# A change to a kernel

A Trainium2 kernel in Tile. Each change is traced through the code before it is run; then its result is given, and at the end why.

## The inputs

From the reference program:

~~~python
D_MODEL = 1024
BATCH = 1
SEQ = 2048
DEPTH = 1
D_MIX = D_MODEL
GLA_WIDTH = D_MIX // 2
GLA_HEADS = 4
GLA_DK = GLA_WIDTH // 2 // GLA_HEADS
GLA_DV = GLA_WIDTH // GLA_HEADS
GLA_RANK = 16
GLA_TAU = 16.0
GLA_CHUNK = 64
DSA_WIDTH = D_MIX - GLA_WIDTH
DSA_HEADS = 8
DSA_DH = DSA_WIDTH // DSA_HEADS
DSA_PATTERN = ((128, 1), (512, 4), (2048, 16))
DSA_BLOCK = 128
REL_BUCKETS = 32
REL_MAX_DIST = 2048
D_FF = 4 * D_MODEL
EPS = 1e-6
NEG = -1e30
IN_SPLITS = (
    GLA_HEADS * GLA_DK,
    GLA_HEADS * GLA_DK,
    GLA_WIDTH,
    GLA_WIDTH,
    GLA_RANK,
    DSA_WIDTH,
    DSA_WIDTH,
    DSA_WIDTH,
)
D_IN = sum(IN_SPLITS)
kernel_name = "hymba_gla_dilated_swa_block"
_drawn_inputs = setup_inputs
def setup_inputs(seed: int = 0) -> dict:
    key = jax.random.key(seed)
    ks = jax.random.split(key, 16)
    f32 = jnp.float32
    nrm = lambda k, shape, scale: jax.random.normal(k, shape, f32) * scale
    return {
        "x": jax.random.normal(ks[0], (BATCH, SEQ, D_MODEL), f32),
        "attn_norm_g": 1.0 + nrm(ks[1], (DEPTH, D_MODEL), 0.02),
        "w_in": nrm(ks[2], (DEPTH, D_MODEL, D_IN), D_MODEL ** -0.5),
        "gla_gate_w2": nrm(ks[3], (DEPTH, GLA_RANK, GLA_HEADS * GLA_DK), GLA_RANK ** -0.5),
        "gla_gate_b": nrm(ks[4], (DEPTH, GLA_HEADS * GLA_DK), 0.1),
        "gla_norm_g": 1.0 + nrm(ks[5], (DEPTH, GLA_WIDTH), 0.02),
        "rel_bias": nrm(ks[6], (REL_BUCKETS, DSA_HEADS), 0.1),
        "w_out": nrm(ks[7], (DEPTH, D_MIX, D_MODEL), D_MIX ** -0.5),
        "mlp_norm_g": 1.0 + nrm(ks[8], (DEPTH, D_MODEL), 0.02),
        "w_ff1": nrm(ks[9], (DEPTH, D_MODEL, D_FF), D_MODEL ** -0.5),
        "w_ff2": nrm(ks[10], (DEPTH, D_FF, D_MODEL), D_FF ** -0.5),
        "final_norm_g": 1.0 + nrm(ks[11], (D_MODEL,), 0.02),
    }
def setup_inputs(seed=0):
    import zlib
    import numpy as np
    out = dict(_drawn_inputs(seed))
    spreads = {}
    factors = {'attn_norm_g': 2.97,
     'gla_gate_b': 3.05,
     'gla_norm_g': 6.558,
     'rel_bias': 6.869,
     'mlp_norm_g': 10.689,
     'final_norm_g': 7.989}
    for name, (base, spread) in spreads.items():
        noise = np.random.default_rng([zlib.crc32(name.encode()), seed]).standard_normal(out[name].shape)
        drawn = base * np.exp(spread * noise) if base else spread * noise
        out[name] = __import__('jax').numpy.asarray(drawn.astype(out[name].dtype))
    for name, factor in factors.items():
        out[name] = (out[name] * factor).astype(out[name].dtype)
    return out
~~~

## The kernel

This version passes the check below. Parts that the changes do not touch are left out, as marked.

~~~python
import math
from contextlib import ExitStack
import numpy as np
import concourse.bass as bass
import concourse.tile as tile
from concourse import mybir
from concourse.masks import make_identity
F32 = mybir.dt.float32
FR = mybir.dt.float32r
I32 = mybir.dt.int32
AF = mybir.ActivationFunctionType
OP = mybir.AluOpType
AX = mybir.AxisListType
S = 2048
D = 1024
NT = S // 128
HT = NT // 2
CH = D // 128
FF = 4096
EPS = 1e-6
BIG = 3e38
NEG = 1e30
GQ, GK, GV, GR, DQ, DK, DV = 0, 256, 512, 1024, 1552, 2064, 2576
DIL = (1, 4, 16)
SLOT = 2112
W1AT = 12
AHEAD, LAG = 2, 2
XG = (6, 7)
XSC = {0: (3,), 1: (4,), 2: (5,), 3: (), 4: (6,)}
TOP = (5,)
OTHER = [7, 9, 10, 11, 12] + [14 * k + n for k in (1, 2, 3) for n in (0, 4, 7, 8, 9)]
G0, GE = 16, 65
RELOAD = (10, 11, 12)
BANKS = {"a": 2, "c": 3, "d": 2, "o": 1}
def emit(tc, a, stop=99):
    nc = tc.nc
    V, A, G, T, SP = nc.vector, nc.scalar, nc.gpsimd, nc.tensor, nc.sync
    es = ExitStack()
    const = es.enter_context(tc.tile_pool(name="const", bufs=1))
    up = es.enter_context(tc.tile_pool(name="up", bufs=1))
    psum = es.enter_context(tc.tile_pool(name="psum", bufs=1, space=bass.MemoryType.PSUM))
    dram = es.enter_context(tc.tile_pool(name="dram", bufs=1, space=bass.MemoryType.DRAM))
    def ps(tag):
        return psum.tile([128, 512], F32, name="ps_" + tag, tag=tag, bufs=BANKS[tag])
    def slot(name, dt=F32, n=SLOT):
        return up.tile([128, SLOT], dt, name=name, tag="u", bufs=25)[:, :n]
    def view(t, shape):
        n = int(np.prod(shape))
        names = "abcd"[:len(shape)]
        return t[:, :n].rearrange(f"p ({' '.join(names)}) -> p {' '.join(names)}", **dict(zip(names, shape)))
    def bcast_row(ap, n):
        return bass.AP(tensor=ap.tensor, offset=ap.offset, ap=[[0, 128], [1, n]])
    def mm3(out, sh, sl, mh, ml, first, last):
        T.matmul(out, sh, mh, start=first, stop=False)
        T.matmul(out, sl, mh, start=False, stop=False)
        T.matmul(out, sh, ml, start=False, stop=last)
    def token_rows(ap, c, row, width=D):
        return bass.AP(tensor=ap.tensor, offset=ap.offset + c * 128 * row,
                       ap=[[row, 16], [16 * row, 8], [1, width]])
    A.preload_act_table_set("natural_log_exp_and_others")
    ident = const.tile([128, 128], F32, name="ident")
    make_identity(nc, ident)
    mhalf = const.tile([128, 4], F32, name="mhalf")
    V.memset(mhalf, -0.5)
    stats = const.tile([128, 96], F32, name="stats")
    stat_at = [0]
    def stat(n=1):
        if stat_at[0] + n > 96:
            stat_at[0] = 0
        s = stats[:, stat_at[0]:stat_at[0] + n]
        stat_at[0] += n
        return s
    def rstd_of(ssq, width, n=1):
        r, r2 = stat(n), stat(n)
        V.tensor_scalar(r, ssq, 1.0 / width, EPS, op0=OP.mult, op1=OP.add)
        G.tensor_tensor(r2, r, mhalf[:, :n], op=OP.pow)
        return r2
    def normed(src, dst, g):
        ss = stat()
        A.activation(dst, src, AF.Square, accum_out=ss)
        r = rstd_of(ss, D)
        V.scalar_tensor_tensor(dst, src, r, g, op0=OP.mult, op1=OP.mult)
    def split_transposed(src, dst, tags="cd"):
        for q in range(2):
            pv = view(ps(tags[q]), (4, 128))
            for k in range(4):
                T.transpose(pv[:, k, :], src[:, (4 * q + k) * 128:(4 * q + k + 1) * 128], ident)
            oh, ol = dst(q)
            A.activation(oh, pv, AF.Copy)
            V.tensor_tensor(ol, pv, oh.bitcast(F32), op=OP.subtract)
    def T_slots(name, n):
        return [[[view(slot(f"{name}{b}{q}{i}", FR), (4, 512)) for i in range(2)] for q in range(2)] for b in range(n)]
    def T_of(m, t):
        return lambda q: [m[t // 4][q][i][:, :, t % 4 * 128:t % 4 * 128 + 128] for i in range(2)]
    def T_at(m, c, b, cols=slice(0, 512)):
        return [m[b][c // 4][i][:, c % 4, cols] for i in range(2)]
    def log_sigmoid(e, p):
        A.activation(e, p, AF.Abs)
        A.activation(e, e, AF.Exp, scale=-1.0)
        A.activation(e, e, AF.Ln, bias=1.0)
        V.scalar_tensor_tensor(e, p, 0.0, e, op0=OP.min, op1=OP.subtract)
    gqD = dram.tile([2, 128, S], F32, name="gqD")
    gkD = dram.tile([2, 128, S], F32, name="gkD")
    gvD = dram.tile([S, 512], F32, name="gvD")
    srD = dram.tile([S, 512], F32, name="srD")
    glD = dram.tile([S, 256], F32, name="glD")
    qD = [dram.tile([2, 128, S], F32, name=f"qD{p}") for p in range(4)]
    kD = [dram.tile([2, 128, S], F32, name=f"kD{p}") for p in range(4)]
    vD = dram.tile([S, 512], F32, name="vD")
    vN = dram.tile([S, 512], F32, name="vN")
    boD = [[dram.tile([S, 132], F32, name=f"boD{p}_{b}") for b in range(2)] for p in range(4)]
    mixD = dram.tile([S, D], F32, name="mixD")
    hD = dram.tile([S, D], F32, name="hD")
    hTD = dram.tile([2, 7, 128, 4, 512], F32, name="hTD")
    actD = dram.tile([7, 2, FF // 256, 128, 512], F32, name="actD")
    tD = dram.tile([2, FF // 256, 128, 512], F32, name="tD")
    rbD = [dram.tile([8, 128, 384], F32, name=f"rbD{d}") for d in range(3)]
# ... lines 118 to 121 left out
    GP = 1056
    xp, bp, acc = slot("xp"), slot("bp"), [slot("acc") for _ in range(3)]
    CX, c11, c12, c21, c22, last = [t[:, GP * q:GP * q + GP] for t in acc for q in range(2)]
    C = [[c11, c12], [c21, c22]]
# ... lines 126 to 128 left out
    def stage():
        stg_at[0] = (stg_at[0] + 1) % 4
        return stg_ring[:, stg_at[0]]
    groups = [("dv", DV, 256), ("gr", GR, 264), ("dq", DQ, 128), ("dk", DK, 128), ("dq", DQ + 256, 128),
              ("dk", DK + 256, 128), ("gq", GQ, 128), ("gk", GK, 128), ("gv", GV, 256)]
    NG = len(groups)
    scales = {"dq": -0.125, "gq": 0.125}
# ... lines 136 to 140 left out
    TF = {j: [slot(f"tb{j}", FR) for _ in range(2)] for j in order}
    TB = {j: [view(t, (4, 512)) for t in TF[j]] for j in order}
    nTD = dram.tile([7, 128, 4, 512], F32, name="nTD")
    def load_w(g, n, k):
        if g < 2 * NG:
            _, c0, w = groups[g % NG]
            SP.dma_start(raws[n][:, k, :, :w], w_in[:, 4 * k:4 * k + 4, c0 + n * w:c0 + n * w + w])
    def prep(at):
# ... lines 149 to 155 left out
        sc = scales.get(kind, 1.0)
        A.activation(hi, src, AF.Copy, scale=sc)
        if sc == 1.0:
            V.tensor_tensor(lo, src, hi.bitcast(F32), op=OP.subtract)
        else:
            V.scalar_tensor_tensor(lo, src, sc, hi.bitcast(F32), op0=OP.mult, op1=OP.subtract)
        if j == 2:
            G.tensor_tensor(a21, a21, a22, op=OP.add)
# ... lines 164 to 175 left out
    def gate(glow, t):
        gT = gTs[t % 2]
        V.memset(gT, 1.0)
        pt = ps("d")
        T.transpose(pt[:16, :128], glow, ident)
        V.tensor_copy(gT[:16], pt[:16, :128])
        pg = ps("d")[:, :256]
        T.matmul(pg, gT, w2b, start=True, stop=True)
        e = stage()[:, :256]
        log_sigmoid(e, pg)
        SP.dma_start(glD[t * 128:t * 128 + 128], e)
    def finish(g, n, k, i):
# ... lines 188 to 190 left out
        if w == 128:
            tk = slice(512 * tb, 512 * tb + 512)
            if kind in ("gq", "gk"):
                A.dma_start((gqD if kind == "gq" else gkD)[n, :, tk], c[:, :512])
                return
            pr = (c0 - (DQ if kind == "dq" else DK)) // 128 + n
            hi = c[:, 512:1024].bitcast(FR)
            A.activation(hi, c[:, :512], AF.Copy)
            V.tensor_tensor(c[:, :512], c[:, :512], hi.bitcast(F32), op=OP.subtract)
            for part in range(2):
                A.dma_start((qD if kind == "dq" else kD)[pr][part, :, tk], c[:, 512 - 512 * part:1024 - 512 * part])
            return
        t = 4 * tb + i
        tk = slice(t * 128, t * 128 + 128)
        s = c[:, i * w:i * w + w]
        if kind == "gr":
# ... lines 207 to 210 left out
            A.activation(sg, sg, AF.Exp)
            V.tensor_tensor(s[:, :m], sg, s[:, :m], op=OP.mult)
            G.tensor_tensor(s[:, :m], s[:, :m], gnB[:, j:j + m], op=OP.mult)
            SP.dma_start(srD[tk, j:j + m], s[:, :m])
            if m < w:
# ... lines 216 to 223 left out
    def product(at, i):
        g, j = jobs[at]
        kind, _, w = groups[g % NG]
        p = ps("acao"[banks[0] % 4])
        banks[0] += 1
        B, W = TB[j], [combs[at % 3][:, q, :, :w] for q in range(2)]
# ... lines 230 to 234 left out
        else:
            p = p[:, :w]
            tk = slice(i * 128, i * 128 + 128)
            for c in range(4):
                mm3(p, B[0][:, c, tk], B[1][:, c, tk], W[0][:, c], W[1][:, c], c == 0, c == 3)
        def rest():
# ... lines 241 to 247 left out
            if j == 1:
                A.activation(ix, q, AF.Copy)
            elif j == 2:
                V.tensor_tensor(i11, q, ix, op=OP.add)
                finish(g, 0, 0, i)
            elif j == 5:
                A.activation(i22, q, AF.Copy)
            elif j == 6:
                V.tensor_tensor(ix, q, ix, op=OP.add)
# ... lines 257 to 260 left out
            elif j == 4:
                A.activation(i21, q, AF.Copy)
            else:
                V.tensor_tensor(ix, q, ix, op=OP.add)
# ... lines 265 to 269 left out
    def bias_rows():
        rb, oh, rbo = xp[:33, :8], view(xp[:33, 8:], (3, 384)), view(xp[:8, 1160:], (2, 384))
        SP.dma_start(rb[:32], a["rel_bias"])
        V.memset(rb[32:33], NEG)
        V.tensor_scalar(rb[:32], rb[:32], -1.0, None, op0=OP.mult)
        SP.dma_start(oh, a["c_onehot"])
        for d in range(3):
            p = ps("o")
            T.matmul(p[:8, :384], rb, oh[:, d], start=True, stop=True)
            o = rbo[:, d % 2]
            V.tensor_copy(o, p[:8, :384])
            SP.dma_start(rbD[d], o[:, None, :].to_broadcast([8, 128, 384]))
    def split(hi, lo, src):
        A.activation(hi, src, AF.Copy)
        V.tensor_tensor(lo, src, hi.bitcast(F32), op=OP.subtract)
    def x_load(t, dst):
        SP.dma_start(dst, token_rows(x2, t, D))
    X = {}
    def x_src(t):
        return (*xs[:6], c22[:, :D], c12[:, :D])[t]
    def x_stat(t):
        ss = stat()
        A.activation(TF[4][0][:, :D], x_src(t), AF.Square, accum_out=ss)
        X[t] = rstd_of(ss, D)
    def x_gain(t):
        if t in XG:
            G.tensor_tensor(x_src(t), x_src(t), gB, op=OP.mult)
    def x_scale(t):
        if t in XG:
            A.activation(xs[t], x_src(t), AF.Copy, scale=X[t])
            return
        for cs in (slice(0, 512), slice(512, D)) if t == 0 else (slice(0, D),):
            V.scalar_tensor_tensor(xs[t][:, cs], x_src(t)[:, cs], X[t], gB[:, cs], op0=OP.mult, op1=OP.mult)
    def transposed(xt):
        out = []
        for q in range(2):
            pv = view(ps("cd"[q]), (4, 128))
            for k in range(4):
                T.transpose(pv[:, k, :], xt[:, (4 * q + k) * 128:(4 * q + k + 1) * 128], ident)
            out.append(pv)
        return out
    def parts(j, i):
        return [v[:, :, i * 128:i * 128 + 128] for v in TB[j]]
    def first_half(t):
# ... lines 314 to 316 left out
        if t < 4:
            split(*parts(1, i), pv[0])
            split(*parts(2, i), pv[1])
            if t == 0:
                x_stat(1)
            A.activation(b11, pv[0], AF.Copy)
            A.activation(b21, pv[1], AF.Copy)
            return
        t1, t2 = [view(xs[t][:, 512 * q:], (4, 128)) for q in range(2)]
        V.tensor_tensor(t1, pv[0], b11, op=OP.subtract)
        V.tensor_tensor(t2, pv[1], t1, op=OP.subtract)
# ... lines 328 to 332 left out
    def last_sums(i):
        split(*parts(7, i), view(xs[i], (4, 128)))
    def second_half():
        b = [view(bp[:, 512 * q:], (4, 128)) for q in range(4)]
        for i in range(4):
# ... lines 338 to 340 left out
            for k in range(2):
# ... lines 342 to 344 left out
                r = rstd_of(ss, D)
                V.scalar_tensor_tensor(xt, xt, r, gB, op0=OP.mult, op1=OP.mult)
            yield
            for k in range(2):
                for q, pv in enumerate(transposed(xp[:, D * k:])):
                    A.activation(b[2 * k + q], pv, AF.Copy)
                yield
            (b11, b21, b12, b22), (t2, t4, t3) = b, [view(xp[:, 512 * q:], (4, 128)) for q in range(3)]
# ... lines 353 to 359 left out
    def reload(j):
        t = (xp, bp)[order.index(j) % 2][:, :2048]
        SP.dma_start(t, nTD[j - 1].rearrange("p c s -> p (c s)"))
        return lambda: split(*[v[:, :2048] for v in TF[j]], t)
# ... lines 364 to 417 left out
                split(*parts(4, i), view(xs[i][:, 512:], (4, 128)))
        for i in range(4):
            last_sums(i)
    prep(6)
    other, back = second_half(), []
    for at in range(5, len(jobs)):
        g = jobs[at][0]
        if at + 2 > 6:
            prep(at + 2)
        if at in (7 * NG - 9, 7 * NG - 8):
            back.append(reload(order[at - 7 * NG + 9]))
        for i in range(4 if groups[g % NG][2] > 128 else 1):
            product(at, i)()
        if g == NG - 1:
            back.pop(0)()
            if at + 2 < 7 * NG:
                back.append(reload(order[at + 2 - 7 * NG + 7]))
        if at in OTHER:
            next(other)
        if at == 7 * (NG + 2):
            bias_rows()
    if stop <= 1:
        es.close()
        return
    def load_head(h):
        pr, hh = divmod(h, 2)
        qs, k1, k2 = slot("qs", FR, S), slot("k1", FR, S), slot("k2", FR, S)
        rows = slice(64 * hh, 64 * hh + 64)
        for dup in range(2):
            half = slice(64 * dup, 64 * dup + 64)
            SP.dma_start(qs[half].bitcast(F32), qD[pr][dup, rows])
            SP.dma_start(k1[half].bitcast(F32), kD[pr][0, rows])
            SP.dma_start(k2[half].bitcast(F32), kD[pr][1, rows])
        return qs, k1, k2
    def load_v(pr, br):
        vt = view(slot("v"), (NT, 130))
        G.memset(vt[:, :, 0:130:129], 1.0)
        v = vt[:, :, 1:129]
        src = vD[:, pr * 128:pr * 128 + 128]
        if br == 0:
            SP.dma_start(v, src.rearrange("(t p) n -> p t n", p=128))
        elif br == 1:
            w = src.rearrange("(b x r i) n -> b x i r n", b=4, r=4, i=8)
            for n in range(NT):
                SP.dma_start(v[:, n], w[n // 4, :, :, n % 4])
        else:
            SP.dma_start(v, vN[:, pr * 128:pr * 128 + 128].rearrange("(p r) n -> p r n", r=16))
        return vt
    nb = [None, None, None]
    def load_bias(d):
        n = 256 if d < 2 else 128
        t = slot(f"nb{d}")
        nb[d] = view(t, (8, n))
        if d == 2:
            nb.append(view(t[:, 1024:], (4, 256)))
        for h in range(8):
            base = rbD[d][h]
            dst = nb[2][:, h] if d == 2 else nb[3][:, h % 4]
            SP.dma_start(dst, bass.AP(tensor=base.tensor, offset=base.offset + 127 + (256 - n),
                                      ap=[[383, 128], [1, n]]))
            if d == 0:
                G.tensor_copy(nb[0][:, h].rearrange("p (w r i) -> p w r i", w=2, r=16),
                              dst.rearrange("p (w i r) -> p w r i", w=2, r=16))
            elif d == 1:
                G.tensor_copy(nb[1][:, h].rearrange("p (w j i) -> p w j i", w=8, j=4),
                              dst.rearrange("p (w i j) -> p w j i", w=8, j=4))
    def q_cols(t, br, n):
        if br == 0:
            return t[:, 128 * n:128 * n + 128]
        if br == 1:
            b, r = divmod(n, 4)
            return t[:, 512 * b + r:512 * b + 512:4]
        return t[:, n::16]
    def windows(br, n):
        step = (1, 4, 1)[br]
        if br == 2:
            return (n, [0]) if n < 15 else (n - 1, [1])
        return (n, [0]) if n < step else (n - step, [0, 1])
    def k_cols(t, br, first):
        if br == 0:
            return t[:, 128 * first:128 * first + 256]
        if br == 1:
            b, r = divmod(first, 4)
            return t.rearrange("p (x r i) -> p r x i", r=4, i=8)[:, r, 16 * b:16 * b + 32, :]
        return t.rearrange("p (x r i) -> p r x i", r=16, i=8)[:, first:first + 2]
    turn = [0]
    ring = {}
    def work(name):
        i = ring.get(name, 0)
        ring[name] = (i + 1) % 4
        return ring[name + "s"][:, i]
    class Unit:
        def __init__(self, b, ns):
            self.b, self.ns = b, ns
            self.blocks = []
        def scores(self):
            br, h = self.b.br, self.b.h
            qs, k1, k2 = self.b.head
            O = self.b.O
            pe = work("pe")
            each = 2 if br < 2 else 1
            for at in range(0, len(self.ns), 2):
                sp = ps("c")
                rest = []
                for e, n in enumerate(self.ns[at:at + 2]):
                    first, used = windows(br, n)
                    q, s = q_cols(qs, br, n), sp[:, 256 * e:256 * e + 256]
                    T.matmul(s, q, k_cols(k1, br, first), start=True, stop=False)
                    yield
                    T.matmul(s, q, k_cols(k2, br, first), start=False, stop=True)
                    w = 128 * len(used)
                    s = s[:, 128 * used[0]:128 * used[0] + w]
                    p = pe[:, 128 * each * (at + e):128 * each * (at + e) + w]
                    rest.append((n, s, p, w, used, first))
                    if e == 0:
                        yield
                for n, s, p, w, used, first in rest:
                    bias = nb[br][:, h, :] if w == 256 or br == 2 else nb[br][:, h, 128:]
                    nm = O[:, n, 130 + h % 2:131 + h % 2]
                    V.tensor_tensor_reduce(p, s, bias, scale=1.0, scalar=BIG, op0=OP.add, op1=OP.min, accum_out=nm)
                    A.activation(p, p, AF.Exp, bias=nm, scale=-1.0)
                    for i, u in enumerate(used):
                        self.blocks.append((p[:, 128 * i:128 * i + 128], n,
                                            first + ((1, 4, 1)[br] if br < 2 else 1) * u, u == used[0], u == used[-1]))
                yield
        def transpose(self):
            pb = ps("d")
            for i, (src, _, _, _, _) in enumerate(self.blocks):
                T.transpose(pb[:, i * 128:i * 128 + 128], src, ident)
                if i < len(self.blocks) - 1:
                    yield
            w = 128 * len(self.blocks)
            self.pt = work("pt")
            turn[0] ^= 1
            if turn[0]:
                A.activation(self.pt[:, :w], pb[:, :w], AF.Copy)
            else:
                V.tensor_copy(self.pt[:, :w], pb[:, :w])
            yield
        def values(self):
            hh = self.b.h % 2
            cols = slice(hh * 65, hh * 65 + 65)
            for i, (_, n, blk, first, last) in enumerate(self.blocks):
                if n % 4 == 0 and first:
                    self.b.opsum = view(ps("o"), (4, 65))
                T.matmul(self.b.opsum[:, n % 4], self.pt[:, i * 128:i * 128 + 128], self.b.v[:, blk, cols],
                         start=first, stop=last)
                if n % 4 == 3 and last:
                    V.tensor_copy(self.b.O[:, n - 3:n + 1, cols], self.b.opsum)
                yield
    class Branch:
        pass
    def store_branch(pr, br, O):
        dst = boD[pr][br - 1]
        if br == 1:
            SP.dma_start(dst.rearrange("(b p r) n -> p b (r n)", b=4, r=4),
                         O.rearrange("p (b r) n -> p b (r n)", b=4))
        else:
            SP.dma_start(dst.rearrange("(p r) n -> p (r n)", r=16), O.rearrange("p r n -> p (r n)"))
    def combine(pr, O1, part):
        X = V if pr == 3 else G
        ts = slice(4 * part, 4 * part + 4)
        u = slot("cmb")
        R = [O1[:, ts]]
        for b in range(2):
            r = view(u[:, 528 * b:], (4, 132))
            SP.dma_start(r, boD[pr][b].rearrange("(t p) n -> p t n", p=128)[:, ts])
            R.append(r)
        acc = view(u[:, 1056:], (4, 2, 64))
        E = view(u[:, 1568:], (3, 4, 2))
        Z = view(u[:, 1592:], (2, 4, 2))
        M = view(u[:, 1608:], (4, 2))
        nm = [r[:, :, 130:132] for r in R]
        den = [r[:, :, 0:130:129] for r in R]
        V.tensor_tensor(M, nm[0], nm[1], op=OP.min)
        V.tensor_tensor(M, M, nm[2], op=OP.min)
        for b in range(3):
            V.tensor_tensor(E[:, b], M, nm[b], op=OP.subtract)
        A.activation(E, E, AF.Exp)
        V.tensor_tensor(Z[:, 0], E[:, 0], den[0], op=OP.mult)
        for b in (1, 2):
            V.tensor_tensor(Z[:, 1], E[:, b], den[b], op=OP.mult)
            V.tensor_tensor(Z[:, 0], Z[:, 0], Z[:, 1], op=OP.add)
        V.reciprocal(Z[:, 1], Z[:, 0])
        for b in range(3):
            V.tensor_tensor(E[:, b], E[:, b], Z[:, 1], op=OP.mult)
        for b in range(3):
            r = R[b][:, :, 1:129].rearrange("p t (h e) -> p t h e", h=2)
            wb = E[:, b].unsqueeze(3).to_broadcast([128, 4, 2, 64])
            if b == 0:
                X.tensor_tensor(acc, r, wb, op=OP.mult)
            else:
                X.tensor_tensor(r, r, wb, op=OP.mult)
                X.tensor_tensor(acc, acc, r, op=OP.add)
        SP.dma_start(mixD[:, 512 + 128 * pr:640 + 128 * pr].rearrange("(t p) n -> p t n", p=128)[:, ts],
                     acc.rearrange("p t h e -> p t (h e)"))
    gst = {}
    def gla_start():
        u = slot("gla")
        gst["AT"] = [view(u[:, 512 * i:], (2, 2, 128)) for i in range(2)]
        gst["SS"] = [view(u[:, 1024 + 256 * i:], (2, 128)) for i in range(2)]
        gst["w"] = [u[:, 1536 + 2 * i:1538 + 2 * i] for i in range(2)]
        gst["ss"] = [u[:, 1540 + 4 * i:1544 + 4 * i] for i in range(2)]
        gst["rT"] = u[:, 1552:1682]
        G.memset(u[:, :1552], 0.0)
        SP.dma_start(gst["rT"], a["c_cum"])
        cm = u[:, 1684:1812].bitcast(I32)
        SP.dma_start(cm, a["c_causal"])
        gst["cm"] = cm
    def gla_tile(t):
        ld, wk = slot("gld"), slot("gwk")
        tk = slice(t * 128, t * 128 + 128)
        gq, gk = view(ld, (2, 128)), view(ld[:, 256:], (2, 128))
        g, gv, sr = ld[:, 512:768], ld[:, 768:1280], ld[:, 1280:1792]
        SP.dma_start(gq, gqD.rearrange("j p s -> p j s")[:, :, tk])
        SP.dma_start(gk, gkD.rearrange("j p s -> p j s")[:, :, tk])
        SP.dma_start(g, glD[tk])
        SP.dma_start(gv, gvD[tk])
        SP.dma_start(sr, srD[tk])
        ep, em = view(wk, (2, 130)), view(wk[:, 260:], (2, 128))
        kn, tt = view(wk[:, 516:], (2, 128)), view(wk[:, 772:], (2, 128))
        o, sq = view(wk[:, 1028:], (4, 128)), view(wk[:, 1540:], (4, 128))
        pb = view(ps("a"), (2, 256))
        for j in range(2):
            T.matmul(pb[:, j, :130], g[:, j * 128:j * 128 + 128], gst["rT"], start=True, stop=True)
        yield
        A.activation(ep, pb[:, :, :130], AF.Exp)
        A.activation(em, pb[:, :, :128], AF.Exp, scale=-1.0)
        V.tensor_tensor(ep[:, :, :128], ep[:, :, :128], gq, op=OP.mult)
        V.tensor_tensor(em, em, gk, op=OP.mult)
        st = gst["SS"][t % 2]
        if t:
            told, ed = gst["T"]
            w = gst["w"][t % 2]
            V.tensor_tensor(w, ed, ep[:, :, 128], op=OP.mult)
            for j in range(2):
                V.tensor_scalar(st[:, j], told[:, j], w[:, j:j + 1], None, op0=OP.mult)
        yield
        at = gst["AT"][t % 2]
        ov = o.rearrange("p (j s) e -> p s j e", s=2)
        for s in range(2):
            r = slice(64 * s, 64 * s + 64)
            pa = view(ps("a"), (2, 128))
            for j in range(2):
                T.matmul(pa[:, j], em[r, j], ep[r, j, :128], start=True, stop=True)
            V.copy_predicated(at[:, s], gst["cm"][:, None, :].to_broadcast([128, 2, 128]), pa)
        yield
        for s in range(2):
            r = slice(64 * s, 64 * s + 64)
            po = view(ps("a"), (2, 128))
            for j in range(2):
                h = 2 * j + s
                T.matmul(po[:, j], at[:, s, j], gv[:, h * 128:h * 128 + 128], start=True, stop=False)
                T.matmul(po[:, j], ep[r, j, :128], st[r, j], start=False, stop=True)
            A.activation(ov[:, s], po, AF.Copy)
        yield
        if t + 1 < NT:
            pk = view(ps("a"), (2, 128))
            for j in range(2):
                T.transpose(pk[:, j], em[:, j], ident)
            A.activation(kn, pk, AF.Copy)
            yield
            pi = view(ps("a"), (2, 256))
            for j in range(2):
                T.matmul(pi[:, j], kn[:, j], gv[:, j * 256:j * 256 + 256], start=True, stop=True)
            for s in range(2):
                r = slice(64 * s, 64 * s + 64)
                V.tensor_tensor(tt[r], st[r], pi[r, :, s * 128:s * 128 + 128], op=OP.add)
            gst["T"] = tt, ep[:, :, 129]
        A.activation(sq, o, AF.Square)
        ss = gst["ss"][t % 2]
        V.tensor_reduce(ss, sq, axis=AX.X, op=OP.add)
        rr = rstd_of(ss, 128, 4)
        G.tensor_tensor(o, o, view(sr, (4, 128)), op=OP.mult)
        V.tensor_tensor(o, o, rr.unsqueeze(2).to_broadcast([128, 4, 128]), op=OP.mult)
        SP.dma_start(token_rows(mixD, t, D, width=512), o.rearrange("p h e -> p (h e)"))
    wo = a["w_out"].rearrange("o (c p) n -> p (o c) n", p=128)
    WO = []
    def load_wo(n):
        for c in range(len(WO), len(WO) + n):
            raw = slot("woraw")[:, :D]
            w = view(slot("wo", FR), (2, D))
            SP.dma_start(raw, wo[:, c])
            A.activation(w[:, 0], raw, AF.Copy)
            V.tensor_tensor(w[:, 1], raw, w[:, 0].bitcast(F32), op=OP.subtract)
            WO.append(w)
    nxt = load_head(0)
    ring["pes"], ring["pts"] = view(slot("pe"), (4, 512)), view(slot("pt"), (4, 512))
    vs = {(0, br): load_v(0, br) for br in (2, 1, 0)}
    for d in (2, 1, 0):
        load_bias(d)
    gla_start()
    WOAT = {(7, 2): 3, (7, 1): 2, (6, 0): 2, (7, 0): 1}
    pairs = {}
    st = {"nxt": nxt}
    def alternate(*streams):
        streams = list(streams)
        while streams:
            for x in list(streams):
                if next(x, streams) is streams:
                    streams.remove(x)
    def before(b):
        pr, hh = divmod(b.h, 2)
        if (pr, "O") not in pairs:
            pairs[pr, "O"] = [view(slot(f"O{br}"), (NT, 132)) for br in range(3)]
        if b.h not in pairs:
            pairs[b.h] = st["nxt"]
            if b.h < 7:
                st["nxt"] = load_head(b.h + 1)
        b.head, b.O = pairs[b.h], pairs[pr, "O"][b.br]
        if (b.h, b.br) in WOAT:
            load_wo(WOAT[b.h, b.br])
    def after(b):
        pr, hh = divmod(b.h, 2)
        if hh and b.br:
            store_branch(pr, b.br, b.O)
        if hh and pr < 3:
            vs[pr + 1, b.br] = load_v(pr + 1, b.br)
        if pr and not hh:
            for part in {2: (0,), 1: (1, 2), 0: (3,)}[b.br]:
                combine(pr - 1, pairs[pr - 1, "O"][0], part)
    units = []
    for pr in range(4):
        seq = [(hh, br) for hh in range(2) for br in (2, 1, 0)]
        if pr == 3:
            seq = [(0, 2), (0, 1), (1, 2), (1, 1), (0, 0), (1, 0)]
        for hh, br in seq:
            b = Branch()
            b.h, b.br = 2 * pr + hh, br
            m = 4 if br == 2 else 2
            for n in range(0, NT, m):
                units.append(Unit(b, range(n, n + m)))
    NU = len(units)
    gla = (x for t in range(NT) for x in gla_tile(t))
    for k in range(-AHEAD, NU + LAG):
        tr, pv, sc = iter(()), iter(()), iter(())
        if 0 <= k < NU:
            tr = units[k].transpose()
        if 0 <= k - LAG:
            u = units[k - LAG]
            u.b.v = vs[u.b.h // 2, u.b.br]
            pv = u.values()
        if k + AHEAD < NU:
            u = units[k + AHEAD]
            if u.ns[0] == 0:
                before(u.b)
            sc = u.scores()
        alternate(pv, sc, tr)
        if k >= G0 and (k - G0) * GE // 100 > (k - G0 - 1) * GE // 100:
            next(gla, None)
        if 0 <= k - LAG:
            u = units[k - LAG]
            if u.b.h == 7 and u.b.br == 0 and u.ns[-1] % 4 == 3 and u.ns[-1] < 15:
                combine(3, u.b.O, u.ns[-1] // 4)
            if u.ns[-1] == NT - 1:
                after(u.b)
    done = pairs[3, "O"][0]
    for _ in gla:
        pass
    combine(3, done, 3)
    if stop <= 2:
        es.close()
        return
    gs = slot("gs")
    gM, gF = gs[:, :D], gs[:, D:2 * D]
    SP.dma_start(gM, bcast_row(a["mlp_norm_g"], D))
    SP.dma_start(gF, bcast_row(a["final_norm_g"], D))
    bb, tb = slot("bb"), slot("tb")
    rb, TF, TB = [slot("rb")], {}, {}
    def norm_to_T(src, dst, t):
        normed(src, dst, gM)
        half, i = t // HT, t % 4
        b = [view(bb[:, 512 * q:], (4, 128)) for q in range(4)]
        k = t % HT // 4
        for q, pv in enumerate(transposed(dst)):
            A.activation(b[2 * k + q], pv, AF.Copy)
        if k == 0:
            return
        (b11, b21, b12, b22), (t2, t4, t3) = b, [view(tb[:, 512 * q:], (4, 128)) for q in range(3)]
        V.tensor_tensor(b12, b12, b11, op=OP.subtract)
        V.tensor_tensor(t2, b22, b12, op=OP.subtract)
        V.tensor_tensor(t4, b21, t2, op=OP.subtract)
        V.tensor_tensor(t3, t2, b11, op=OP.subtract)
        for j, v in ((1, b11), (2, b21), (5, b12), (6, t2), (3, b22), (4, t4), (7, t3)):
            SP.dma_start(hTD[half, j - 1][:, :, i * 128:i * 128 + 128], v)
    turns = [0]
    def reload(j, half):
        t = rb[turns[0] % len(rb)][:, :2048]
        turns[0] += 1
        SP.dma_start(t, hTD[half, j - 1].rearrange("p c s -> p (c s)"))
        def rest():
            if j not in TF:
                TF[j] = [slot(f"hb{j}", FR) for _ in range(2)]
                TB[j] = [view(v, (4, 512)) for v in TF[j]]
            split(*[v[:, :2048] for v in TF[j]], t)
        return rest
    def mix_T(t):
        u = view(slot("mx"), (2, D))
        for cs in (slice(0, 512), slice(512, D)) if t in (0, 4) else (slice(0, D),):
            SP.dma_start(u[:, 0, cs], mixD[t * 128:t * 128 + 128, cs])
        SP.dma_start(u[:, 1], x2[t * 128:t * 128 + 128])
        m = view(slot("mT", FR), (2, CH, 128))
        for q, pv in enumerate(transposed(u[:, 0])):
            split(*[m[:, i, 4 * q:4 * q + 4] for i in range(2)], pv)
        return u, m
    w1 = a["w_ff1"].rearrange("o (c p) n -> p (o c) n", p=128)
    NP = FF // 256
    jobs1 = [(g, j) for g in range(2 * NP) for j in order]
    raw1, combs1, acc1 = [], [], []
    def load_w1(g):
        if g < 2 * NP:
            if len(raw1) < 2:
                raw1.append(view(slot("w1raw"), (CH, 256)))
            g0 = g % NP * 256
            SP.dma_start(raw1[g % 2], w1[:, :, g0:g0 + 256])
    def prep1(at):
        if at >= len(jobs1):
            return
        g, j = jobs1[at]
        if not combs1:
            combs1.extend(view(c[:, 1024 * q:], (2, 4, 128)) for c in [slot("w1comb", FR) for _ in range(2)]
                          for q in range(2))
        r = raw1[g % 2]
        (a11, a12), (a21, a22) = [[r[:, 4 * k:4 * k + 4, n * 128:n * 128 + 128] for k in range(2)] for n in range(2)]
        c = combs1[at % 4]
        split(c[:, 0], c[:, 1], {1: a11, 2: a12, 5: a21, 6: a21, 3: a12, 4: a22, 7: a21}[j])
        if j == 2:
            V.tensor_tensor(a21, a21, a22, op=OP.add)
        if j == 5:
            V.tensor_tensor(a21, a21, a11, op=OP.subtract)
            V.tensor_tensor(a12, a12, a21, op=OP.subtract)
        if j == 6:
            V.tensor_tensor(a21, a22, a21, op=OP.subtract)
        if j == 7:
            load_w1(g + 2)
    tags = list("acdcadco")
    def bank():
        tags.append(tags.pop(0))
        return ps(tags[-1])
    def product1(at):
        g, j = jobs1[at]
        half, gh = divmod(g, NP)
        if not acc1:
            acc = [slot("acc1") for _ in range(4)]
            acc1.extend(t[:, 512 * q:512 * q + 512] for t in acc for q in range(4))
        X, c11, c12, c21, c22, s2, s4 = acc1[7 * (g % 2):7 * (g % 2) + 7]
        p = bank()
        B, W = TB[j], combs1[at % 4]
        for c in range(4):
            mm3(p, W[:, 0, c], W[:, 1, c], B[0][:, c], B[1][:, c], c == 0, c == 3)
        def square(v):
            A.activation(v, v, AF.Relu)
            A.activation(v, v, AF.Square)
        def store(q, n, v):
            q.dma_start(actD[n - 1, half, gh], v)
        if j in (1, 5, 4):
            A.activation({1: X, 5: c22, 4: c21}[j], p, AF.Copy)
        elif j == 2:
            V.tensor_tensor(c11, p, X, op=OP.add)
            square(c11)
            store(A, 1, c11)
        elif j == 6:
            V.tensor_tensor(X, p, X, op=OP.add)
            V.tensor_tensor(c12, X, c22, op=OP.add)
        elif j == 3:
            V.tensor_tensor(c12, p, c12, op=OP.add)
            square(c12)
        else:
# ... lines 886 to 898 left out
    tiles = [8 * half + i + 4 * k for half in range(2) for i in range(4) for k in range(2)]
    nxt = mix_T(tiles[0])
    late = None
    back = []
    for at, t in enumerate(tiles):
# ... lines 904 to 906 left out
        h = u[:, 1]
        p = [ps("a"), ps("a")]
        parts_ = 2 if at < 2 else 1
        for q in range(parts_):
            for n in range(2):
                cs = slice(n * 512, n * 512 + 512)
                for c in range(q * CH // parts_, (q + 1) * CH // parts_):
                    mm3(p[n], m[:, 0, c], m[:, 1, c], WO[c][:, 0, cs], WO[c][:, 1, cs], c == 0, c == CH - 1)
                if q == parts_ - 1:
                    V.tensor_tensor(h[:, cs], p[n], u[:, 1, cs], op=OP.add)
        SP.dma_start(hD[t * 128:t * 128 + 128], h)
        if late is not None:
            norm_to_T(*late)
        if back:
            back.pop()()
        if at in RELOAD:
# ... lines 923 to 933 left out
    raw_a, comb_a, raw_b, comb_b, sums = [], [], [], [], {}
    def load_a(n):
        if n < 4 * len(phases):
            j, half = phases[n // 4]
            if len(raw_a) < 2:
                raw_a.append(view(slot("ra"), (4, 512)))
            SP.dma_start(raw_a[n % 2], actD[j - 1, half, 4 * (n % 4):4 * (n % 4) + 4].rearrange("c p s -> p c s"))
    def prep_a(n):
        if n >= 8 * len(phases):
            return
        if len(comb_a) < 3:
            comb_a.append(view(slot("ca", FR), (2, 2, 512)))
        c = comb_a[n % 3]
        split(c[:, 0], c[:, 1], raw_a[n // 2 % 2][:, n % 2 * 2:n % 2 * 2 + 2])
        if n % 2:
            load_a(n // 2 + 2)
    def load_b(n):
        if n >= 56:
            return
        j, c = order2[n // 8], 2 * (n % 8)
        if len(raw_b) < 2:
            raw_b.append(view(slot("rb2"), (2, 2, 512)))
        pairs2 = tD.rearrange("k c p s -> k p c s")
        of = {(k, m): w2[:, 2 * c + k:2 * c + k + 3:2, 512 * m:512 * m + 512] for k in range(2) for m in range(2)}
        kept = [pairs2[k][:, c:c + 2] for k in range(2)]
        for at, v in enumerate({1: [of[0, 0]], 2: [of[1, 0]], 5: [of[0, 1], of[0, 0]], 6: [of[1, 1], kept[0]],
                                3: [of[1, 1]], 4: [of[1, 0], kept[1]], 7: [of[1, 1], of[0, 1]]}[j]):
            SP.dma_start(raw_b[n % 2][:, at], v)
# ... lines 962 to 974 left out
    def load_h(v, half, t, n):
        rows = hD[1024 * half + 512 * t:1024 * half + 512 * t + 512, 512 * n:512 * n + 512]
        SP.dma_start(v, rows.rearrange("(i p) n -> p i n", p=128))
    def output(C, half, t, i, last=False):
        scr = sums["scr"][:, 512 * (i % 4):512 * (i % 4) + 512]
        ss = stat(2)
        for n in range(2):
            A.activation(scr, C[n], AF.Square, accum_out=ss[:, n:n + 1])
            if n == 0:
                G.tensor_tensor(C[0], C[0], gF[:, :512], op=OP.mult)
        s1 = stat()
        V.tensor_tensor(s1, ss[:, 0:1], ss[:, 1:2], op=OP.add)
        r = rstd_of(s1, D)
        V.scalar_tensor_tensor(C[1], C[1], r, gF[:, 512:], op0=OP.mult, op1=OP.mult)
        A.activation(C[0], C[0], AF.Copy, scale=r)
        row = 1024 * half + 512 * t + i * 128
        SP.dma_start(out2[row:row + 128, 512:], C[1])
        (A if last else SP).dma_start(out2[row:row + 128, :512], C[0])
    def taken(ph, i, p):
        j, half = phases[ph]
        R = sums.setdefault(half, {})
# ... lines 996 to 1003 left out
        def add(x, y):
            V.tensor_tensor(x, x, y, op=OP.add)
        if j == 1:
            A.activation(X, p, AF.Copy)
            add(ca, p)
        elif j == 2:
# ... lines 1010 to 1029 left out
    def mm2(p, n, c, i):
        l, r = comb_a[n % 3], comb_b[n % 8]
        tk = slice(i * 128, i * 128 + 128)
        mm3(p, l[:, 0, c, tk], l[:, 1, c, tk], r[:, 0, c], r[:, 1, c], n % 8 == 0 and c == 0, n % 8 == 7 and c == 1)
    back = [*back, reload(order[len(RELOAD)], 0)]
    load_w1(1)
    for at in range(7):
# ... lines 1037 to 1045 left out
    for at in range(7, len(jobs1)):
        if at in (7 * NP - 9, 7 * NP - 8):
# ... lines 1048 to 1058 left out
        if at in (len(jobs1) - 4, len(jobs1) - 2):
# ... lines 1060 to 1062 left out
    BAT = {1: 0, 2: 1, 4: 2, 5: 3, 7: 4, 9: 5, 10: 6, 12: 7}
    left = None
    for ph, (j, half) in enumerate(phases):
        P = [bank() for _ in range(4)]
# ... lines 1067 to 1088 left out
def _order():
    r, i = np.divmod(np.arange(128), 8)
    return 16 * i + r
def _buckets(dist):
    n = np.maximum(dist, 0)
    large = 16 + (np.log(np.maximum(n, 1) / 16) / math.log(2048 / 16) * 16).astype(np.int32)
    return np.where(n < 16, n, np.minimum(large, 31)).astype(np.int32)
def _constants():
# ... lines 1097 to 1099 left out
        row = np.where((steps >= 0) & (steps <= 128), _buckets(steps * dil), 32)
# ... lines 1101 to 1103 left out
    first = (o < 64).astype(np.float32)
    cum[:, :128] = (o[:, None] <= o[None, :]).astype(np.float32) - first[:, None]
    cum[:, 128] = first
    cum[:, 129] = 1.0 - first
    causal = (o[:, None] <= o[None, :]).astype(np.int32)
    return {"c_onehot": onehot, "c_cum": cum / 16.0, "c_causal": causal}
_INS = ["x", "attn_norm_g", "w_in", "gla_gate_w2", "gla_gate_b", "gla_norm_g", "rel_bias", "w_out",
        "mlp_norm_g", "w_ff1", "w_ff2", "final_norm_g"]
def build(nc, inputs, stop=99):
    arrays, aps = {}, {}
    for name in _INS:
        arrays[name] = np.ascontiguousarray(inputs[name])
    arrays.update(_constants())
    for name, v in arrays.items():
        aps[name] = nc.dram_tensor(name, v.shape, mybir.dt.from_np(v.dtype), kind="ExternalInput").ap()
    aps["out"] = nc.dram_tensor("out", (1, S, D), F32, kind="ExternalOutput").ap()
    with tile.TileContext(nc, schedule_with_timeline_sim=True) as tc:
        emit(tc, aps, stop)
    return arrays
def kernel(**inputs):
    import concourse.bacc as bacc
    from concourse.bass_utils import run_bass_kernel_spmd
    nc = bacc.Bacc("TRN2", target_bir_lowering=False, num_devices=1)
    arrays = build(nc, inputs)
    r = run_bass_kernel_spmd(nc, [arrays], core_ids=[0])
    return r.results[0]["out"]
~~~

## The check

Each version is built for the chip and then run in the instruction-level simulator with its race detector on. The run must end, and the outputs must be finite and agree with the reference within bounds. A version can fail by a data race, a semaphore race, a deadlock, NaN or inf, wrong values, a read of memory that it has not written, or a refusal by the build. The simulator fills memory that was never written with NaN and refuses most reads of bytes that still belong to an earlier tile. Tile gives a tile its slot at its first write; tiles of one tag take their slots in the order in which the code first writes them, while other ready work may be reordered; a deadlock over slots is found when the kernel is built.

## Change 1, to the kernel above

~~~diff
--- before.py
+++ after.py
@@ -615,7 +615,7 @@
     def gla_start():
         u = slot("gla")
         gst["AT"] = [view(u[:, 512 * i:], (2, 2, 128)) for i in range(2)]
-        gst["SS"] = [view(u[:, 1024 + 256 * i:], (2, 128)) for i in range(2)]
+        gst["SS"] = view(u[:, 1024:], (2, 2, 128))
         gst["w"] = [u[:, 1536 + 2 * i:1538 + 2 * i] for i in range(2)]
         gst["ss"] = [u[:, 1540 + 4 * i:1544 + 4 * i] for i in range(2)]
         gst["rT"] = u[:, 1552:1682]
@@ -645,31 +645,32 @@
         A.activation(em, pb[:, :, :128], AF.Exp, scale=-1.0)
         V.tensor_tensor(ep[:, :, :128], ep[:, :, :128], gq, op=OP.mult)
         V.tensor_tensor(em, em, gk, op=OP.mult)
-        st = gst["SS"][t % 2]
+        st = gst["SS"]
         if t:
             told, ed = gst["T"]
             w = gst["w"][t % 2]
             V.tensor_tensor(w, ed, ep[:, :, 128], op=OP.mult)
-            for j in range(2):
-                V.tensor_scalar(st[:, j], told[:, j], w[:, j:j + 1], None, op0=OP.mult)
+            for s in range(2):
+                r = slice(64 * s, 64 * s + 64)
+                V.tensor_tensor(st[r, :, s], told[r], w[r].unsqueeze(2).to_broadcast([64, 2, 128]), op=OP.mult)
         yield
         at = gst["AT"][t % 2]
-        ov = o.rearrange("p (j s) e -> p s j e", s=2)
+        pa = view(ps("a"), (2, 2, 128))
         for s in range(2):
             r = slice(64 * s, 64 * s + 64)
-            pa = view(ps("a"), (2, 128))
             for j in range(2):
-                T.matmul(pa[:, j], em[r, j], ep[r, j, :128], start=True, stop=True)
-            V.copy_predicated(at[:, s], gst["cm"][:, None, :].to_broadcast([128, 2, 128]), pa)
+                T.matmul(pa[:, j, s], em[r, j], ep[r, j, :128], start=True, stop=True)
+        V.copy_predicated(at.rearrange("p j s e -> p (j s) e"), gst["cm"][:, None, :].to_broadcast([128, 4, 128]),
+                          pa.rearrange("p j s e -> p (j s) e"))
         yield
-        for s in range(2):
-            r = slice(64 * s, 64 * s + 64)
-            po = view(ps("a"), (2, 128))
-            for j in range(2):
+        po = view(ps("a"), (2, 256))
+        for j in range(2):
+            T.matmul(po[:, j], ep[:, j, :128], st[:, j].rearrange("p s e -> p (s e)"), start=True, stop=False)
+            for s in range(2):
                 h = 2 * j + s
-                T.matmul(po[:, j], at[:, s, j], gv[:, h * 128:h * 128 + 128], start=True, stop=False)
-                T.matmul(po[:, j], ep[r, j, :128], st[r, j], start=False, stop=True)
-            A.activation(ov[:, s], po, AF.Copy)
+                T.matmul(po[:, j, s * 128:s * 128 + 128], at[:, j, s], gv[:, h * 128:h * 128 + 128],
+                         start=False, stop=s == 1)
+        A.activation(o.rearrange("p (j s) e -> p j (s e)", s=2), po, AF.Copy)
         yield
         if t + 1 < NT:
             pk = view(ps("a"), (2, 128))
@@ -682,7 +683,7 @@
                 T.matmul(pi[:, j], kn[:, j], gv[:, j * 256:j * 256 + 256], start=True, stop=True)
             for s in range(2):
                 r = slice(64 * s, 64 * s + 64)
-                V.tensor_tensor(tt[r], st[r], pi[r, :, s * 128:s * 128 + 128], op=OP.add)
+                V.tensor_tensor(tt[r], st[r, :, s], pi[r, :, s * 128:s * 128 + 128], op=OP.add)
             gst["T"] = tt, ep[:, :, 129]
         A.activation(sq, o, AF.Square)
         ss = gst["ss"][t % 2]
~~~

### Trace

1. The diff, hunk by hunk.
- Hunk 1: `gst["SS"]` becomes one (2, 2, 128) view of `u[:, 1024:1536]`, indexed (j, s, e), in place of two (2, 128) buffers.
- Hunk 2a: `st` is no longer picked by `t % 2`. Two `tensor_scalar` ops become two `tensor_tensor` ops on partition halves, writing `st[r, :, s]`.
- Hunk 2b: `pa` becomes one (2, 2, 128) tile of tag "a" for both `s`, and one `copy_predicated` fills `at` as (j, s).
- Hunk 2c: `po` becomes one (2, 256) tile of tag "a". Each j gets a K=128 state matmul and two `at` matmuls. One ScalarE copy goes into `o`.
- Hunk 3: the state update reads `st[r, :, s]`.

2. Is all of `st` written before its first read? It spans 1024 + 512 = 1536, where `w` begins, so nothing overlaps. `G.memset(u[:, :1552], 0.0)` covers it. At t = 0 the state matmul reads zeros. For t ≥ 1 only `st[0:64, :, 0]` and `st[64:128, :, 1]` are rewritten, so the off-diagonal blocks stay 0 through t = 15. The memset closes this.

3. Does the single `st` buffer race? At t = 1 VectorE writes `st` after the t = 0 matmul and the `tt` add have read it. These are ordinary accesses to the tile `u`, and Tile tracks write-after-read on them. The source `told` is `tt` in the previous `gwk` slot, a different buffer, so no update is in place.

4. Are the new VectorE operands legal? `told[r]` is [64, 2, 128] and `w[r]` broadcast is [64, 2, 128]. Both SBUF inputs start at partition 0 for s = 0 and at 64 for s = 1. The Trainium skill, "VectorE: DVE Perf Modes", says the back end refuses a `tensor_tensor` whose SBUF inputs start on different partitions, and these agree. In hunk 3, `st[r, :, s]` and `pi[r, ...]` both start at 64·s, with a single PSUM input. `copy_predicated` has one PSUM input, `pa`, and the mask `cm` at partition 0, all [128, 4, 128].

5. Do the values of `po` hold? For j = 0, `ep[:, 0, :128]` contracts over 128 partitions with `st[:, 0]` as 256 columns. Columns 0:128 (s = 0) are nonzero only on partitions 0:64, and columns 128:256 only on 64:128. That equals the old `ep[r, j]` × `st[r, j]` per head, provided `ep` is finite, and each half already entered the old products. `at[:, j, s]` matches `pa[:, j, s]`, head h = 2j + s. `o` as `p j (s e)` places head 2j + s at column block 2j + s. Entries of `at` above the causal mask stay 0 from the memset.

6. Do the written-bits of `po` survive? The order is:
- j = 0 state matmul, `start=True`: clears the bank's bits, writes columns 0:256.
- s = 0 adds on 0:128, and s = 1 adds on 128:256 with `stop=True`.
- j = 1 state matmul, `start=True`: clears the bits, not the data, and writes 256:512. Its two adds follow.

The Trainium skill, "PSUM — Partial Sum Buffer", states that matmuls start and complete in program order, so group 0 ends before group 1 clears. All six matmuls use K = 128, M = 128, the full array. The s = 0 add carries `stop=False` although nothing follows on its columns. The same page says the last flag has no effect on hardware, so the sums stand.

7. PSUM slots. Tag "a" has `BANKS["a"] = 2`. Before the change a tile took pb, pa, pa, po, po, pk, pi, seven allocations. Now it takes pb, pa, po, pk, pi, five, and three at t = 15. `pa` and `po` are 512 fp32 each, exactly one 2 KiB bank. Each tile's reader comes before the write two allocations later: `pb` is read by the Exp activations, `pa` by `copy_predicated`, `po` by the copy. Two slots are enough, and no cycle forms.

8. Which array rows and which bank do the four `pa` matmuls use? With `T.matmul(pa[:, j, s], em[r, j], ep[r, j, :128], start=True, stop=True)`:
- s = 0, j = 0: operands on partitions 0:64, output columns 0:128.
- s = 0, j = 1: partitions 0:64, columns 256:384.
- s = 1, j = 0: partitions 64:128, columns 128:256.
- s = 1, j = 1: partitions 64:128, columns 384:512.

The operands' start partition fixes the row tile, so s = 0 runs on rows 0–63 and s = 1 on rows 64–127. Each output has M = 128 and covers all four quadrants of the same bank.

9. Does anything separate matmul 2 (s = 0, j = 1) from matmul 3 (s = 1, j = 0)? They are neighbours on TensorE in the same generator segment, with no `yield` between them. In the old code `pa = view(ps("a"), (2, 128))` stood inside the `s` loop, so each row tile had its own live tile and its own bank. The change moves that line out of the loop. The `copy_predicated` that read the first `pa` moves out as well. Between these two TensorE instructions Tile gives queue order only, with no semaphore.

10. Is queue order enough here? Step 6 used program order for full-array matmuls, which do not share the array. Matmuls on different row tiles overlap in time, starting a few ns apart. The PSUM page quotes AWS that different row tiles may not access one bank at the same time and that software has to synchronise them. It records error 1004 for such writes into one bank × quadrant at four or more fp32 columns, and says disjoint columns do not help. These writes are 128 columns wide. Matmuls 2 and 3 thus write one bank from different row tiles with nothing ordering them: a PSUM bank conflict.

11. When is it met? `gla_tile(0)` reaches it on its third `next(gla)`, after `k >= G0` (16). It repeats for every t from 0 to 15. The scheduler could place an unrelated matmul between the two, but that adds no semaphore between the s = 0 and s = 1 writes.

12. Remaining places. The old pair `at[:, s, j]` (K = 128) followed by `ep[r, j]` (K = 64) is gone from `po`, so that bank now sees only full-array writes. SBUF use is unchanged. The left-out lines do not bear on any of these steps.

13. Weighing. Initialisation, shapes, written-bits, slot counts and arithmetic of the block-diagonal state all close. One fault remains: the s = 0 and s = 1 score matmuls share the single `pa` bank from different row tiles, in every GLA tile, first at t = 0. The Trainium skill does not say whether the builder rejects this form at build time, so the printed lines point to the run. The forecast is that the race detector reports a PSUM bank conflict on `pa`.

Verdict before the run: it fails with a data race (chance of passing: 14 in 100).

### Result

The version failed with a data race.

~~~text
PsumBankConflict: PSUM bank conflict (core 0): PE WRITE(ps_a_5865) and the earlier PE WRITE(ps_a_5865) both use PSUM bank 5, partitions 0-31, and nothing orders them: the earlier instruction is PE instruction #3461 and engine PE is only synchronized with PE instructions through #3438. PSUM collision: two Tensor Engine matmuls from different row tiles (stationary operands at SBUF partitions 0 and 64, tiling mode 64x128) write the same PSUM bank quadrant (partitions 0-127 and 0-127) without ordering. The PE array runs different row tiles of one tiling mode concurrently; on trn2 this is NRT error 1004 (PSUM_COLLISION) at 4 or more fp32 columns per matmul and silently wrong sums at 1-2 columns.
Prior Instruction I-5867 :  PE Matmult out=[dt.float32@ps_a_5865_set+256:[[512, 128], [1, 128]]] in=[dt.float32@gwk_5736_set+130:[[2112, 64], [1, 128]], dt.float32@gwk_5736_set+388:[[2112, 64], [1, 128]]] start_tensor_calc=True stop_tensor_calc=True tile_size=(64, 128) tile_position=(0, 0) 
Current Instruction I-5868 :  PE Matmult out=[dt.float32@ps_a_5865_set+128:[[512, 128], [1, 128]]] in=[dt.float32@gwk_5736_set+135168:[[2112, 64], [1, 128]], dt.float32@gwk_5736_set+135428:[[2112, 64], [1, 128]]] start_tensor_calc=True stop_tensor_calc=True tile_size=(64, 128) tile_position=(64, 0) 
~~~

## Trying a fix

Steps 8 to 10 found this fault. `ps_a_5865` is the shared `pa`: I-5867 writes offset 256, s = 0, j = 1, and I-5868 writes offset 128, s = 1, j = 0, from row positions (0, 0) and (64, 0). Each row tile needs its own live bank.

~~~diff
--- before.py
+++ after.py
@@ -656,11 +656,10 @@
         yield
         at = gst["AT"][t % 2]
-        pa = view(ps("a"), (2, 2, 128))
         for s in range(2):
             r = slice(64 * s, 64 * s + 64)
+            pa = view(ps("a"), (2, 128))
             for j in range(2):
-                T.matmul(pa[:, j, s], em[r, j], ep[r, j, :128], start=True, stop=True)
-        V.copy_predicated(at.rearrange("p j s e -> p (j s) e"), gst["cm"][:, None, :].to_broadcast([128, 4, 128]),
-                          pa.rearrange("p j s e -> p (j s) e"))
+                T.matmul(pa[:, j], em[r, j], ep[r, j, :128], start=True, stop=True)
+            V.copy_predicated(at[:, :, s], gst["cm"][:, None, :].to_broadcast([128, 2, 128]), pa)
         yield
         po = view(ps("a"), (2, 256))
~~~

Tag `a` has two slots, so the two `pa` tiles hold different banks, and `po` waits for the first `copy_predicated`. Allocations per full tile become six, still below the original seven. `at[:, :, s]` is a strided [128, 2, 128] output and keeps the order (j, s) that `po` reads. The new risk is that stride; a hidden one is the s = 0 add into `po` with `stop=False`, which had not yet been reached. Both look smaller than the gain. Chance of passing: 85 in 100.

The patched version passed the check.

The passing run confirms that score matmuls with one bank per row tile clear the race detector, and that the strided `at[:, :, s]` output and the `stop=False` add into `po` give values within bounds; the patched version was not run on a chip. The patch cures the fault, since the two row tiles may still run concurrently, each in its own bank. It gives up the shared `pa` and its single `copy_predicated`.

## Why change 1 failed

The deciding rule comes from the Trainium skill, "PSUM — Partial Sum Buffer": different row tiles must not access one bank at once, and software has to keep them apart, because queue order does not. The page records the collision error for writes this wide, so the version would fail on a chip too. Before the change, `pa = view(ps("a"), (2, 128))` inside the `s` loop gave each row tile its own live bank.

The trace in hindsight. Steps 8 to 10 decided it: they placed s = 0 and s = 1 on different row tiles and named matmuls 2 and 3. The result settles step 13's doubt: the build accepted the form and the run reported the conflict. The patched version keeps the single `st`, the broadcast `tensor_tensor` and the merged `po`, so what steps 2 to 6 conclude of them agrees with its passing run. What steps 4 and 5 say of the merged `pa` and its single [128, 4, 128] `copy_predicated` was not tested by that run, which drops both. The message does not print t, so step 11's first meeting at t = 0 is likely, not shown.

To carry over. When a change merges several PSUM tiles into one bank, check the start partition of the operands of every matmul that writes it: matmuls from different row tiles of one tiling mode run concurrently, so where they write the same bank quadrant each row tile needs its own bank, or a wait or an explicit drain between them, even on disjoint columns.
